# A change to a kernel

A Trainium2 kernel in raw Bass. Each change is traced through the code before it is run; then its result is given, and at the end why.

## The inputs

From the reference program:

~~~python
D_MODEL = 1024
BATCH = 1
SEQ = 256
DEPTH = 2
MIX_WIDTH = D_MODEL
RWKV_WIDTH = MIX_WIDTH // 2
HEAD_SIZE = 64
RWKV_HEADS = RWKV_WIDTH // HEAD_SIZE
DECAY_LORA = 64
AAA_LORA = 64
MV_LORA = 32
GATE_LORA = 128
RWKV_COLS = 3 * RWKV_WIDTH + DECAY_LORA + AAA_LORA + GATE_LORA
POOL_WIDTH = MIX_WIDTH - RWKV_WIDTH
POOL_WINDOWS = (2, 4, 8, 16)
POOL_GROUP = POOL_WIDTH // len(POOL_WINDOWS)
IN_COLS = RWKV_COLS + POOL_WIDTH
GN_EPS = 64e-5
NORM_EPS = 1e-6
N_KEYS = 128
N_EXPERTS = N_KEYS * N_KEYS
PEER_HEADS = 8
PEER_QDIM = 256
PEER_HALF = PEER_QDIM // 2
PEER_TOPK = 16
TOK_BLOCK = 128
N_A_LAYERS = DEPTH // 2
N_B_LAYERS = DEPTH - N_A_LAYERS
D_RNN = D_MODEL
LRU_HEADS = 4
LRU_BLOCK = D_RNN // LRU_HEADS
CONV_WIDTH = 4
LRU_C = 8.0
MLA_HEADS = 16
QK_NOPE = 64
QK_ROPE = 32
V_HEAD = 64
Q_LORA = 384
KV_LORA = 256
ROPE_THETA = 10000.0
Q_BLOCK = 128
ATTN_SCALE = 1.0 / math.sqrt(QK_NOPE + QK_ROPE)
N_EXPERTS_2 = N_KEYS * N_KEYS
PEER_HALF_2 = PEER_QDIM // 2
def setup_inputs(seed=0):
    out = dict(first_inputs(seed))
    for name, value in second_inputs(seed + 1).items():
        if name != "x":
            out[name + "_2"] = value
    return out
def setup_inputs(seed=0):
    import zlib
    import numpy as np
    out = dict(_drawn_inputs(seed))
    spreads = {}
    factors = {'ln1_g': 4.77,
     'w_up': 5.05,
     'a0': 3.014,
     'a_up': 3.254,
     'vres_down': 5.455,
     'vres_mu': 6.845,
     'vres_v0': 5.183,
     'vres_up': 5.301,
     'k_k': 43.416,
     'k_a': 4.692,
     'r_k': 3.383,
     'lnx_g': 23.485,
     'lnx_b': 21.514,
     'pool_scale': 5.471,
     'ln2_g': 3.833,
     'lnf_g': 3.636,
     'norm_mix_g_2': 2.712,
     'norm_ffn_g_2': 3.09,
     'lru_ba_2': 8.0,
     'lru_bx_2': 5.598,
     'kv_ada_b_2': 5.929,
     'kv_norm_g_2': 8.0,
     'mla_kv_latent_g_2': 7.328,
     'mla_q_latent_g_2': 8.0,
     'final_g_2': 7.761}
    for name, (base, spread) in spreads.items():
        noise = np.random.default_rng([zlib.crc32(name.encode()), seed]).standard_normal(out[name].shape)
        drawn = base * np.exp(spread * noise) if base else spread * noise
        out[name] = __import__('jax').numpy.asarray(drawn.astype(out[name].dtype))
    for name, factor in factors.items():
        out[name] = (out[name] * factor).astype(out[name].dtype)
    return out
~~~

## The kernel

This version passes the check below. Parts that the changes do not touch are left out, as marked.

~~~python
from contextlib import ExitStack, contextmanager
import numpy as np
import concourse.bass as bass
from concourse import mybir
F32 = mybir.dt.float32
F32R = mybir.dt.float32r
U32 = mybir.dt.uint32
I32 = mybir.dt.int32
ALU = mybir.AluOpType
ACT = mybir.ActivationFunctionType
AX = mybir.AxisListType
P = 128
T = 256
D = 1024
DC = D // P
# ... lines 16 to 20 left out
HEADS = 8
# ... lines 22 to 33 left out
SPL = 2
# ... lines 35 to 58 left out
SEGS = {}
# ... lines 60 to 72 left out
        for name, count in mix + [(f"q{l}", 16)]:
# ... lines 74 to 84 left out
TAKEN = {}
_e = 0
for _name in SEGS:
    TAKEN[_name] = _e
# ... lines 89 to 99 left out
FOLDS_BEFORE = [0, 0, 48, 96, 160]
# ... lines 101 to 103 left out
POOL_LOWERS = TT * STEPS // 2
ONES_AT = STEPS + PAIRS + 5
def by_pool(k):
    return k % 2 == 1 and k < TT * STEPS
SMALL = {"mix0": 64, "mix1": 128, "mix2": 144, "mix3": 176}
NORMS_BEFORE = {"out0": 1, "out1": 3, "lout": 6, "wo": 8}
HSPLIT = {"ffn0": 3, "ffn1": 6, "ffn2": 9, "ffn3": 13, "wo": 11}
EB = 4
# ... lines 112 to 117 stand in the diff
PRODUCTS = []
for _name in ("LT", "L", "L2T", "T1T", "T2T", "At", "Bt", "Kt", "Vt",
              "Z0", "X1", "XT1", "Z1", "X2", "XT2", "Gm", "Z2", "X3", "XT3", "Z3", "X4", "XT4", "Z4", "XT5",
              "XA", "U0", "RpT", "Q", "W", "Y"):
    PRODUCTS += [(_name, 0), (_name, 1)]
# ... lines 123 to 145 left out
class Seen:
    def __init__(self, eng, chain):
        self.eng, self.chain_sem, self.base, self.here = eng, chain, {}, None
    def __call__(self, sem, k=1):
# ... lines 150 to 152 left out
        else:
            i, per, got = self.here
            got[sem.name] = got.get(sem.name, 0) + k
            at = self.base.get(sem.name, 0) + got[sem.name]
            self.eng.wait_ge(sem, at if i is None else i * per[sem.name] + at)
# ... lines 158 to 162 left out
    def link(self, ins, sem=None):
        sem = sem or self.chain_sem
        ins.then_inc(sem, 1)
        self(sem)
# ... lines 167 to 176 left out
            self.base[s] = self.base.get(s, 0) + turns * k
def build(nc, x_in_dram, w_tiles, u_tiles, v_tiles, params, consts, lora, lru_w, mla_w, mla_uv, keys_t, pool_inv,
          positions, out):
    with ExitStack() as ctx:
        def sb(name, shape, dt=F32):
# ... lines 182 to 187 stand in the diff
        t_lo = sb("t_lo", [P, SPL, D], F32R)
# ... lines 189 to 194 stand in the diff
        mods = sb("mods", [P, 48])
        mod_kv = sb("mod_kv", [P, 16])
        gain = sb("gain", [P, DC])
        c_act = sb("c_act", [P, 2, DC])
        acc = sb("acc", [P, D])
# ... lines 200 to 202 left out
        ps = ctx.enter_context(nc.psum_tensor("ps", [P, 8, 512], F32))
        row_sums = lambda bank: ps[:, bank:bank + 3:2, 0:1].rearrange("p t one -> p (t one)")
        rinv_all = ps[:, 2, 0:T]
        ident, ones, head_ones, iota = (cst[:, k, :] for k in range(4))
        def pcol(name):
            a, n = PCOLS[name]
            return par[:, a:a + n]
        def carve(spec):
            at, got = 0, {}
# ... lines 212 to 238 left out
        wide = carve([("w", (DC, T))])["w"]
# ... lines 240 to 269 left out
        SC_SLOT = TK_SLOT - TT * 16 * P // T
        assert SC_SLOT > STEPS + PAIRS + 2 and TK_SLOT > LATE > SC_SLOT + 2 and (LATE + 1) % EB == 0 and KEYS - LATE == GROUPS + 1
        tk = carve([("w", (DC, T)), ("keys", (16, P)), ("q", (16, T)), ("gap", (SC_SLOT * T - 8192,)),
# ... lines 273 to 312 left out
        hi_done = sem("hi_done")
        lo_done = sem("lo_done")
# ... lines 315 to 317 left out
        tile_used = sem("tile_used")
        taken = sem("taken")
# ... lines 320 to 329 left out
        row_turned = sem("row_turned")
# ... lines 331 to 338 left out
        rinv_wide = sem("rinv_wide")
        lat_squares = sem("lat_squares")
        squares_added = sem("squares_added")
        lat_sums = sem("lat_sums")
        ms_ready = sem("ms_ready")
        root = sem("root")
# ... lines 345 to 350 stand in the diff
        lora_in = sem("lora_in")
        lora_mm = sem("lora_mm")
        dec_out = sem("dec_out")
        a_out = sem("a_out")
        gate_out = sem("gate_out")
        vres_mm = sem("vres_mm")
# ... lines 357 to 442 left out
        def _(sp):
# ... lines 444 to 450 left out
            for name, (first, count, source, s0) in SEGS.items():
                def load(n, j, k, i, name=name, source=source, s0=s0):
# ... lines 453 to 456 left out
                    else:
                        sp.wait_ge(lo_done, n - RAW + 1)
# ... lines 459 to 470 left out
                if name == "in0":
# ... lines 472 to 477 left out
                    for t in range(16):
                        if t < RAW:
                            sp.wait_ge(lo_done, count - RAW + t + 1)
# ... lines 481 to 493 left out
            for c in range(DC):
                sp.wait_ge(fin, c + 1)
                sp.dma_start(out[:, c, :], wide[:, c, :]).then_inc(out_done, 16)
            sp.wait_ge(out_done, 16 * DC)
        @block.gpsimd
        def _(pool):
# ... lines 500 to 508 left out
            def lower_halves(l):
                first = SEGS[f"u{l}"][0]
                for k in range(1, TT * STEPS, 2):
# ... lines 512 to 515 left out
                    pool.wait_ge(hi_done, j + 1)
                    pool.tensor_tensor(t_lo[:, j % SPL, :], raw[:, j % RAW, :], t_hi[:, j % SPL, :].bitcast(F32),
                                       ALU.subtract).then_inc(lo_by_pool, 1)
# ... lines 519 to 533 left out
            def moving_averages(l):
                zp, inv = rk["zp"], rk["inv"]
                pool.wait_ge(taken, TAKEN[f"in{l}"] + SEGS[f"in{l}"][1])
# ... lines 537 to 556 left out
                pool.tensor_tensor(rk["bonus"], rk["bonus"], rk["gate"], ALU.mult).then_inc(gate_bonus, 1)
            for l in range(4):
# ... lines 559 to 575 left out
                else:
                    pool.dma_start(ml["posi"].bitcast(I32), positions[0:1, :].broadcast_to([P, T])).then_inc(pos_in, 16)
# ... lines 578 to 581 left out
                    pool.dma_start(arena[:, a:a + 64 * P].rearrange("p (m k) -> p m k", k=P), mla_w).then_inc(small_in, 16)
                    pool.dma_start(ml["uv"], mla_uv).then_inc(small_in, 16)
                pool.wait_ge(h_split, DC * HSPLIT[f"ffn{l}"])
                pool.dma_start(tk["keys"], keys_t[l]).then_inc(keys_in, 16)
# ... lines 586 to 590 left out
        def _(act):
            seen = Seen(act, chains["act"])
            def upper(n, j, i, name):
                early = (FIRST if name == "in0" else FIRST + 16) // RAW
                turn = (j // RAW + 1 + early) if i is None else i + (j // RAW + 1 + early)
                act.wait_ge(loaded[j % RAW], turn * 16)
                if j >= SPL:
                    act.wait_ge(tile_used, n - SPL + 1)
                act.copy(t_hi[:, j % SPL, :], raw[:, j % RAW, :]).then_inc(hi_done, 1)
            def ahead(name):
                first = SEGS[name][0]
                upper(first, first, None, name)
# ... lines 603 to 617 stand in the diff
                    upper(n, j, i, name)
                    take_out(k, j % 2).then_inc(taken, 1)
                tiles_in_loops(act, first + 2, count - 2, step)
                for k in (count - 2, count - 1):
                    act.wait_ge(tile_used, first + k + 1)
                    take_out(k, (first + k) % 2).then_inc(taken, 1)
                    if then:
                        upper(first + k + 2, first + k + 2, None, then)
            def at(k):
                return bass.ds(k, 1) if not isinstance(k, int) else slice(k, k + 1)
            def square_of(c):
                act.activation(wide[:, c, :], x[:, c, :], ACT.Square).then_inc(squares, 1)
# ... lines 630 to 633 left out
            def norm(bank=2):
                seen(sumsq)
                act.activation(root_of_row, row_sums(bank), ACT.Sqrt, scale=1.0 / D, bias=eps[:, 0:1]).then_inc(root, 1)
            def modulate(shift):
                for c in range(DC):
                    seen(normed)
                    act.activation(h_hi[:, c, :], wide[:, c, :], ACT.Identity, bias=shift[:, c:c + 1]).then_inc(h_up, 1)
            def split_upper(ready):
                for c in range(DC):
                    seen(ready)
                    act.copy(h_hi[:, c, :], wide[:, c, :]).then_inc(h_up, 1)
            def rwkv(l):
# ... lines 646 to 650 left out
                def beside(p):
                    if p + s == 1:
                        act.wait_ge(taken, got + 1)
                        act.activation(rw[0:64, 12, :], rw[0:64, 12, :], ACT.Tanh).then_inc(lora_in, 1)
                    if p + s == 2:
                        act.wait_ge(taken, got + 2)
                        act.activation(rw[:, 13, :], rw[:, 13, :], ACT.Sigmoid).then_inc(lora_in, 1)
                    if 1 <= p <= 4:
                        g = p - 1
                        act.wait_ge(taken, got + s + p)
# ... lines 661 to 663 left out
                    if p == 3:
                        seen(lora_mm)
                        for g in range(G4):
                            ins = act.activation(rk["dec"][:, g, :], quarter(2, g), ACT.Sigmoid,
                                                 bias=pcol(f"w0{l}")[:, g:g + 1])
                        ins.then_inc(dec_out, 1)
                    elif p == 4:
                        for g in range(G4):
                            ins = act.activation(rk["a"][:, g, :], quarter(4, g), ACT.Sigmoid,
                                                 bias=pcol(f"a0{l}")[:, g:g + 1])
                        seen.link(ins, a_out)
                    elif p == 5:
                        for g in range(G4):
                            ins = act.activation(rk["kp"][:, g, :], rk["a"][:, g, :], ACT.Identity, bias=gain[:, g:g + 1],
                                                 scale=k_a[:, g:g + 1])
                        ins.then_inc(kp_in, 1)
                    elif p == 6:
                        if l:
                            seen(vres_mm)
                            for g in range(G4):
                                ins = act.activation(rk["R"][:, g, :], quarter(2, g), ACT.Sigmoid,
                                                     bias=pcol("vres_v0")[:, g:g + 1])
# ... lines 686 to 689 left out
                    elif p == 8:
                        seen(cum_ready)
                        act.activation(rk["Pc"], rk["A"], ACT.Exp, scale=-DECAY).then_inc(decays, 1)
# ... lines 693 to 695 left out
                    elif p == 10:
                        of = lambda b: b.rearrange("p g (c t) -> p (g c) t", t=CH)
                        act.wait_ge(decays, 3 * l + 2)
                        act.copy(of(rk["Pprev"])[:, :, 1:], of(rk["Pc"])[:, :, 0:CH - 1]).then_inc(decays, 1)
# ... lines 700 to 705 left out
                for k in range(count):
# ... lines 707 to 709 left out
                    act.wait_ge(tile_used, n + 1)
                    if 14 <= m < 18:
                        act.wait_ge(taken, got + k)
                        act.copy(rk["zp"][:, m - 14, 16:], ps[:, n % 2, 0:T]).then_inc(taken, 1)
# ... lines 714 to 720 left out
                act.copy(pairs(rk["bonus"]), ps[:, 2:4, :]).then_inc(bonus_out, 1)
# ... lines 722 to 725 left out
                for g in range(G4):
                    ins = act.activation(rk["bonus"][:, g, :], rk["bonus"][:, g, :], ACT.Identity,
                                         bias=pcol(f"lnx_b{l}")[:, g:g + 1])
# ... lines 729 to 732 left out
                for g in range(G4):
                    ins = act.activation(rk["gate"][:, g, :], rk["gate"][:, g, :], ACT.Identity,
                                         scale=pcol(f"lnx_g{l}")[:, g:g + 1])
                ins.then_inc(gate_gained, 1)
                seen(pool_mm)
                for g in range(G4):
                    act.activation(h_hi[:, 4 + g, :], pooled_sums(g), ACT.Identity,
                                   scale=pcol(f"pool_scale{l}")[:, g:g + 1]).then_inc(h_up, 1)
# ... lines 741 to 746 left out
                for c in range(G4):
                    seen(mix_ready)
                    act.copy(h_hi[:, c, :], wide[:, c, :]).then_inc(h_up, 1)
            def chunks(l):
                def out_of(name, k):
                    act.wait_ge(pe_blk, l * PAIR_STEPS + NTH[name, k] + 1)
                    act.copy(pair_at[k][name], pair_bank(NTH[name, k] % 8)).then_inc(blk_copied, 1)
# ... lines 754 to 756 left out
            def lru():
# ... lines 758 to 787 left out
                act.activation(sp[:, 1, :], sp[:, 1, :], ACT.Ln, bias=ones[:, 0:1]).then_inc(sp_b, 1)
                for k in range(count):
# ... lines 790 to 792 left out
                    act.wait_ge(tile_used, n + 1)
                    to = lr["rp"][:, k, 3:] if k < 8 else lr["gate"][:, k - 8, :]
                    act.copy(to, ps[:, n % 2, 0:T]).then_inc(taken, 1)
# ... lines 796 to 821 left out
                act.wait_ge(taken, got + 16)
                for c in range(DC):
                    act.activation(lr["gate"][:, c, :], lr["gate"][:, c, :], ACT.Gelu).then_inc(gelu_out, 1)
                ahead("lout")
                split_upper(mix_ready)
            def attention():
                pairs = lambda v, j: v[:, 2 * j:2 * j + 2, :].rearrange("p a t -> p (a t)")
                def take(to, bank):
                    seen(kv_mm)
                    act.copy(to, ps[:, bank, :]).then_inc(kv_out, 1)
# ... lines 832 to 841 left out
                def turned(h):
                    seen(pt_mm)
                    act.copy(ml["pT"][:, h % 2].rearrange("p a t -> p (a t)"), ps[:, 4 + h % 2, :]).then_inc(pt_out, 1)
                def attended(j):
                    seen(av_mm)
                    act.copy(h_hi[:, j, :], ps[:, 6, 0:T]).then_inc(av_up, 1)
# ... lines 848 to 851 left out
                for k in range(3):
                    if k == 0:
                        upper(first + 2, first + 2, None, "dq")
                    act.wait_ge(tile_used, first + k + 1)
                    act.copy(ml["cq"][:, k, :], ps[:, (first + k) % 2, 0:T]).then_inc(taken, 1)
# ... lines 857 to 886 left out
            def modulate_for(which, then):
                first = SEGS[then][0]
                if which == "mix0":
                    act.wait_ge(x_in, 16)
                    for c in range(DC):
                        square_of(c)
                    norm()
                    ahead(then)
                    modulate(mods[:, 0:8])
# ... lines 896 to 905 stand in the diff
                        squares_from(arena_free, 0)
                    else:
                        squares_from(x_new, DC * (0 if which == "mix1" else 2))
                    norm(4 if which == "mix2" else 2)
                    if which == "kv":
                        modulate(mod_kv[:, 0:8])
                    else:
                        modulate(mods[:, 0:8])
# ... lines 914 to 921 left out
            def weights(l, m):
                act.wait_ge(away_done, GROUPS * l + m + 1)
                for q in range(4):
                    t = 8 * m + 4 + q
                    ins = act.activation(hot_cols[m % 2][:, 4 + q, :], hot_cols[m % 2][:, 4 + q, :], ACT.Relu,
                                         bias=sel[:, 2, t:t + 1], scale=minus_w[:, 4 * m + q:4 * m + q + 1])
                ins.then_inc(weighted, 1)
            def tiles_and_hots(l):
# ... lines 930 to 932 left out
                for k in range(LATE, KEYS):
                    b = (first + k) % 2
                    if k + 2 < KEYS:
                        upper(first + k + 2, first + k + 2, None, name)
                    elif k + 2 == KEYS:
                        upper(below, below, None, f"v{l}")
                    else:
                        act.wait_ge(tile_used, first + k + 1)
                    act.activation(ps[:, b, 0:T], ps[:, b, 0:T], ACT.Gelu).then_inc(act_up, 1)
# ... lines 942 to 949 stand in the diff
                        act.copy(tk["sc"][:, tt, 4 * b:4 * b + 4, :].rearrange("p a k -> p (a k)"),
                                 ps[:, 2 + b, :]).then_inc(score_out, 1)
                name = f"u{l}"
                first = SEGS[name][0]
                def gelu(k):
                    act.wait_ge(taken, TAKEN[name] + k + 1)
                    act.activation(act_slot(k, None), act_slot(k, None), ACT.Gelu).then_inc(lifted, 1)
                for k in range(2, LATE + 2):
                    if k == SC_SLOT + 2:
                        seen(ranked)
                    act.wait_ge(tile_used, first + k - 1)
                    act.copy(act_slot(k - 2, None), by_quads(ps[:, (first + k) % 2, T:2 * T])).then_inc(copied, 1)
                    upper(first + k, first + k, None, name)
                    if k in (SOFT + 3, STEPS + SOFT + 3):
                        seen(sm_in)
                        act.activation(tk["e"][:, 2], tk["e"][:, 2], ACT.Exp).then_inc(sm_exp, 1)
# ... lines 966 to 978 left out
                def upper_gated(k, i, j):
                    act.copy(by_quads(wa_hi[:, j % 4, :]), act_slot(k, i)).then_inc(wah, 1)
# ... lines 981 to 987 left out
                act.wait_ge(tile_used, first + KEYS)
# ... lines 989 to 993 left out
            act.activation(c_act[:, 0, :], pcol("c0"), ACT.Silu).then_inc(c_ready, 1)
            act.activation(c_act[:, 1, :], pcol("c1"), ACT.Silu).then_inc(c_ready, 1)
            for l in range(4):
                if l == 3:
                    modulate_for("kv", "dkv")
                    attention()
                else:
                    modulate_for(f"mix{l}", ("in0", "in1", "lin")[l])
                    if l < 2:
                        rwkv(l)
# ... lines 1004 to 1010 stand in the diff
                    norm()
        @block.vector
        def _(dve):
            seen = Seen(dve, chains["dve"])
            link = seen.link
            tts, ts, stt, cp = dve.tensor_tensor, dve.tensor_scalar, dve.scalar_tensor_tensor, dve.tensor_copy
            def lower(n, j, name):
                dve.wait_ge(hi_done, n + 1)
                tts(t_lo[:, j % SPL, :], raw[:, j % RAW, :], t_hi[:, j % SPL, :].bitcast(F32),
                    ALU.subtract).then_inc(lo_done, 1)
            def ahead(name):
                first = SEGS[name][0]
                lower(first, first, name)
                lower(first + 1, first + 1, name)
            def lowers(name):
                first, count = SEGS[name][:2]
# ... lines 1027 to 1034 stand in the diff
                    dve.wait_ge(squares, DC * NORMS_BEFORE[name] + c + 1)
                    return tts(wide[:, 0, :], wide[:, 0, :], wide[:, c, :], ALU.add)
                for k in range(2, count):
                    lower(first + k, first + k, name)
# ... lines 1039 to 1052 stand in the diff
                if a >= 48:
                    return tts(mod_kv[:, a - 48:b - 48], ps[:, bank, a:b], pcol("kv_ada_b")[:, a - 48:b - 48], ALU.add)
                return tts(mods[:, a:b], ps[:, bank, a:b], bias[:, a:b], ALU.add)
            def modulation(l, groups, bank, turned):
                dve.wait_ge(row_turned, TURNED[l - 1] + turned)
                link(add_bias(l, groups, bank), mod_ready)
# ... lines 1059 to 1100 left out
            def fold_late(l, g, kc, i):
                at = FOLDS_BEFORE[l] * 8 + 64 * g + 16 * (kc // 2 + 1)
                dve.wait_ge(ada_in[kc % 2], at if i is None else i * 64 + at)
# ... lines 1104 to 1112 left out
            def inverse_root():
                seen(root)
                dve.reciprocal(rinv_of_row, root_of_row).then_inc(rinv_rows, 1)
            def scaled_by(to, g, c, done):
                stt(to[:, c, :], x[:, c, :], g[:, c:c + 1], rinv_all, ALU.mult, ALU.mult).then_inc(done, 1)
            def modulated(shift):
                def lower_of(c):
                    seen(h_up)
                    stt(h_lo[:, c, :], wide[:, c, :], shift[:, c:c + 1], h_hi[:, c, :].bitcast(F32), ALU.add, ALU.subtract)\
                        .then_inc(h_split, 1)
                for c in range(DC):
                    scaled_by(wide, gain, c, normed)
                    if c >= 2:
# ... lines 1126 to 1137 stand in the diff
                    dve.wait_ge(row_turned, TURNED[0] + 3)
                    link(add_bias(1, [2], 5))
                if then != "dq":
                    inverse_root()
                    seen(rinv_wide)
                modulated(shift)
                if then == "in1":
                    dve.wait_ge(row_turned, TURNED[0] + 4)
                    link(add_bias(1, [3], 5))
                if then != "dq":
                    lower(first + 1, first + 1, then)
            def split_lower():
                for c in range(DC):
                    seen(h_up)
                    tts(h_lo[:, c, :], wide[:, c, :], h_hi[:, c, :].bitcast(F32), ALU.subtract).then_inc(h_split, 1)
            def rwkv(l):
# ... lines 1154 to 1165 left out
                ts(gain[:, 0:4], pcol(f"k_a{l}"), -1.0, 1.0, ALU.mult, ALU.add).then_inc(omu_ready, 1)
# ... lines 1167 to 1171 left out
                def beside(p):
# ... lines 1173 to 1178 left out
                    elif p == 6:
                        seen(kp_in)
                        dve.wait_ge(taken, TAKEN[name] + s + 4)
                        link(tts(kp, kp, k_in, ALU.mult))
                    elif p == 7:
                        dve.wait_ge(taken, TAKEN[name] + s + 6)
                        reach(0)
                        reach(1)
                    elif p == 8:
                        dve.wait_ge(taken, TAKEN[name] + s + 8)
                        reach(2)
                        reach(3).then_inc(bonus_in, 1)
                    elif p == 9:
# ... lines 1192 to 1194 left out
                        cp(spread(rk["y"]), hn[:, 2, :].unsqueeze(2).broadcast_to([P, 2 * HEADS, CH])).then_inc(kk_inv, 1)
# ... lines 1196 to 1206 left out
                    elif p == 14:
                        tts(rk["B"], rk["B"], Pinv, ALU.mult)
                        if l:
                            seen(vres_out)
                            dve.wait_ge(taken, TAKEN[name] + s + 12)
# ... lines 1212 to 1217 left out
                for k in range(count):
# ... lines 1219 to 1223 left out
                    if not 14 <= m < 18:
                        m = min(m, 14)
                        seen(zm_done)
                        stt(rw[:, m, 1:], ps[:, n % 2, 0:T - 1], mu[:, m:m + 1], rw[:, m, 1:], ALU.mult, ALU.add)\
                            .then_inc(taken, 1)
# ... lines 1229 to 1231 left out
                dve.wait_ge(taken, TAKEN[name] + count)
# ... lines 1233 to 1288 left out
                def read_out(k):
                    cp(chunks_of(rk["y"], k), pair_bank(NTH["Y", k] % 8)).then_inc(state_out, 1)
# ... lines 1291 to 1306 left out
                for b in range(2):
                    seen(mean_mm)
                    stt(y[:, b], ps[:, 2 + b, :], -1.0 / 64, y[:, b], ALU.mult, ALU.add).then_inc(centred, 1)
                def pooled_lower(b):
                    seen(h_up, 2)
                    for g in (2 * b, 2 * b + 1):
                        stt(h_lo[:, 4 + g, :], pooled_sums(g), pcol(f"pool_scale{l}")[:, g:g + 1],
                            h_hi[:, 4 + g, :].bitcast(F32), ALU.mult, ALU.subtract).then_inc(h_split, 1)
                pooled_lower(0)
                seen(gate_gained)
                for b in range(2):
                    seen(var_in)
                    tts(y[:, b], y[:, b], halves(rk["gate"])[:, b], ALU.mult)
                seen(var_root)
                link(dve.reciprocal(hn[:, 2, :], hn[:, 1, :]))
                cp(spread(d1), hn[:, 2, :].unsqueeze(2).broadcast_to([P, 2 * HEADS, CH])).then_inc(var_inv, 1)
# ... lines 1323 to 1325 left out
                for b in range(2):
                    link(tts(y[:, b], y[:, b], ps[:, 2 + b, :], ALU.mult))
                    for g in (2 * b, 2 * b + 1):
                        tts(wide[:, g, :], rk["y"][:, g, :], rk["bonus"][:, g, :], ALU.add).then_inc(mix_ready, 1)
                for c in range(G4):
                    seen(h_up)
# ... lines 1332 to 1338 stand in the diff
                rp, xc, ig, tau, sp = (lr[n] for n in ("rp", "xc", "ig", "tau", "sp"))
                first, count = SEGS["lin"][:2]
                got = TAKEN["lin"]
                w = lambda k, c: pcol("conv_w")[:, 8 * k + c:8 * k + c + 1]
                def conv(c):
                    dve.wait_ge(taken, got + c + 1)
                    link(ts(xc[:, c, :], rp[:, c, 0:T], w(0, c), pcol("conv_b")[:, c:c + 1], ALU.mult, ALU.add))
                    for k in range(1, 4):
                        ins = stt(xc[:, c, :], rp[:, c, k:k + T], w(k, c), xc[:, c, :], ALU.mult, ALU.add)
# ... lines 1348 to 1350 left out
                def one_less(half):
# ... lines 1352 to 1354 left out
                    stt(tau[:, some, :], lr["sq"][:, some, :], 1.0, tau[:, some, :], ALU.add, ALU.mult).then_inc(beta_in, 1)
# ... lines 1356 to 1366 left out
                tts(sp[:, 0, :], sp[:, 0, :], pcol("lam"), ALU.max).then_inc(sp_a, 1)
# ... lines 1368 to 1391 left out
                for c in range(DC):
                    seen(gelu_out)
                    tts(wide[:, c, :], lr["gate"][:, c, :], lr["hs"][:, c, :], ALU.mult).then_inc(mix_ready, 1)
                modulation(2, [2, 3, 4, 5], 4, 6)
                split_lower()
            def attention():
# ... lines 1398 to 1435 left out
                dve.wait_ge(taken, TAKEN["dkv"] + 4)
# ... lines 1437 to 1442 left out
                dve.wait_ge(taken, TAKEN["dq"] + 3)
# ... lines 1444 to 1586 left out
            def gates(l):
# ... lines 1588 to 1599 left out
                def activated(k):
# ... lines 1601 to 1603 left out
                    tts(act_slot(k, None), by_quads(ps[:, b, 0:T]), act_slot(k, None), ALU.mult).then_inc(taken, 1)
                def gate(m):
                    dve.wait_ge(gates_t, GROUPS * l + m + 1)
                    dve.wait_ge(taken, TAKEN[name] + LATE + m + 1)
# ... lines 1608 to 1635 left out
            def experts_out(l):
# ... lines 1637 to 1639 left out
                def lower_gated(k, s, i, j):
                    dve.wait_ge(wah, k + (1 + KEYS * l))
                    tts(by_quads(wa_lo[:, j % 4, :]), act_slot(s, i), by_quads(wa_hi[:, j % 4, :].bitcast(F32)),
                        ALU.subtract).then_inc(wal, 1)
# ... lines 1644 to 1679 left out
                dve.wait_ge(tile_used, first + KEYS)
# ... lines 1681 to 1693 left out
            for l in range(4):
                if l == 3:
                    norm(pcol("kv_g"), mod_kv[:, 8:16], mod_kv[:, 0:8], "dkv")
                    attention()
                else:
                    if l == 0:
                        first_norm()
                    elif l == 1:
                        norm(pcol("mix_g1"), mods[:, 8:16], mods[:, 0:8], "in1")
                    else:
                        norm(pcol("mix_g2"), mods[:, 8:16], mods[:, 0:8], "lin")
                    if l < 2:
# ... lines 1706 to 1714 stand in the diff
                if l == 1:
                    inverse_root()
                    seen(rinv_wide)
                    for c in range(DC):
                        scaled_by(x, pcol("lnf_g"), c, arena_free)
                    seen(arena_free, DC)
                elif l == 3:
                    inverse_root()
                    seen(rinv_wide)
                    for c in range(DC):
                        scaled_by(wide, pcol("final_g"), c, fin)
        @block.tensor
        def _(pe):
            seen = Seen(pe, None)
            mm = pe.matmul
            def products(name, a=0, b=None, fresh=False, chunks=range(DC), midway=None):
                first, count = SEGS[name][:2]
                def step(n, j, k, i, fresh=False):
                    pe.wait_ge(lo_done if fresh else hi_done, n + 1)
                    if not (TAKEN[name] == 0 and i is None and k < 2):
                        pe.wait_ge(taken, k + (TAKEN[name] - 1))
                    o = ps[:, j % 2, 0:T]
                    hi = t_hi[:, j % SPL, :].rearrange("p (c m) -> p c m", c=DC)
                    lo = t_lo[:, j % SPL, :].rearrange("p (c m) -> p c m", c=DC)
                    for m, c in enumerate(chunks):
                        if fresh:
                            if midway and m == 2:
                                midway()
                            seen(h_split)
                        mm(o, hi[:, c, :], h_hi[:, c, :], start=(m == 0), stop=False)
                        mm(o, hi[:, c, :], h_lo[:, c, :], start=False, stop=False)
                        if fresh:
                            ins = mm(o, lo[:, c, :], h_hi[:, c, :], start=False, stop=(m == DC - 1))
                    if not fresh:
                        pe.wait_ge(lo_done, n + 1)
                        for c in range(DC):
                            ins = mm(o, lo[:, c, :], h_hi[:, c, :], start=False, stop=(c == DC - 1))
                    ins.then_inc(tile_used, 1)
                if fresh and TAKEN[name] == 0:
                    step(first, first, 0, None, True)
                    step(first + 1, first + 1, 1, None)
                    a = 2
                elif fresh:
                    step(first, first, 0, None, True)
                    a = 1
                in_loops(pe, name, a, b or count, step)
            def merged(l, a, b):
                name, first = f"u{l}", SEGS[f"u{l}"][0]
                def step(n, j, k, i):
                    pe.wait_ge(hi_done, n + 1)
                    pe.wait_ge(taken, k + (TAKEN[name] - 1))
                    hi = t_hi[:, j % SPL, :].rearrange("p (c m) -> p c m", c=DC)
                    lo = t_lo[:, j % SPL, :].rearrange("p (c m) -> p c m", c=DC)
# ... lines 1768 to 1770 left out
                    if by_pool(j - first):
                        at = POOL_LOWERS * l + (j - first) // 2 + 1
                        pe.wait_ge(lo_by_pool, at if i is None else i * 2 + at)
                    else:
                        pe.wait_ge(lo_done, n + 1)
                    for c in range(DC):
                        ins = mm(ps[:, j % 2, 0:T], lo[:, c, :], h_hi[:, c, :], start=False, stop=(c == DC - 1))
                    ins.then_inc(tile_used, 1)
# ... lines 1779 to 1794 left out
            def spread_rows():
                seen(rinv_rows)
                for tt in range(TT):
                    ins = pe.transpose(ps[:, 2, tt * P:(tt + 1) * P], rinv_of_row[:, tt:tt + 1].broadcast_to([P, P]), ident)
                ins.then_inc(rinv_wide, 1)
            def keep_clock(n, bank):
                for _ in range(n):
                    mm(ps[:, bank, 0:T], ident, cst[:, 0:2, :].rearrange("p a k -> p (a k)"), start=True, stop=True)
            def squares_of_out(name):
                seen(squares_added)
                for c in (0, 6, 7):
                    if c:
                        pe.wait_ge(squares, DC * NORMS_BEFORE[name] + c + 1)
                    for tt in range(TT):
                        ins = mm(ps[:, 2 + 2 * tt, 0:1], wide[:, c, tt * P:(tt + 1) * P], ones[:, 0:1], start=(c == 0),
                                 stop=(c == DC - 1))
                seen.skip(squares, DC)
                ins.then_inc(sumsq, 1)
# ... lines 1813 to 1823 left out
            def by_token(src, bank, ready=None):
                for g in range(G4):
                    if ready and g % 2 == 0:
                        seen(ready)
                    for tt in range(TT):
                        at = tt * HEADS + 2 * g
# ... lines 1830 to 2015 left out
            def attention():
# ... lines 2017 to 2058 left out
                def attend(j):
                    pe.wait_ge(pt_out, 2 * j + 2)
                    if j:
                        pe.wait_ge(h_split, DC * HSPLIT["wo"] + j)
# ... lines 2063 to 2094 left out
                for j in range(AH // 2):
                    if j + 1 < AH // 2:
                        scores(j + 1)
                    if j in (0, 2, 4):
                        queries_up(2 * (j // 2 + 1), 7, (9, 14, 15)[j // 2])
                    if j >= 1:
                        attend(j - 1)
                    turn_weights(2 * j)
# ... lines 2103 to 2110 stand in the diff
                    for b in range(4):
                        if tt:
                            seen(score_out)
                        for k in range(4):
                            hp = 4 * b + k
                            ins = mm(ps[:, 2 + b, k * P:(k + 1) * P], tk["q"][:, hp, tt * P:(tt + 1) * P],
                                     tk["keys"][:, hp, :], start=True, stop=True)
# ... lines 2118 to 2129 left out
                def gate(m):
# ... lines 2131 to 2146 left out
                def step(n, j, k, i):
                    pe.wait_ge(hi_done, n + 1)
# ... lines 2149 to 2158 left out
                    pe.wait_ge(lo_done, n + 1)
# ... lines 2160 to 2162 left out
                    ins.then_inc(tile_used, 1)
# ... lines 2164 to 2189 left out
            for l in range(4):
# ... lines 2191 to 2204 left out
                    lru()
                else:
                    attention()
                name = ("out0", "out1", "lout", "wo")[l]
                if l < 2:
# ... lines 2210 to 2220 stand in the diff
                    spread_rows()
def _by_chunk(a, n):
    a = np.asarray(a)
    return np.moveaxis(a.reshape(*a.shape[:-1], n, P), -1, 0)
def _tiles(w, pad=0):
# ... lines 2226 to 2340 left out
~~~

## The check

Each version is built for the chip and then run in the instruction-level simulator with its race detector on. The run must end, and the outputs must be finite and agree with the reference within bounds. A version can fail by a data race, a semaphore race, a deadlock, NaN or inf, wrong values, a read of memory that it has not written, or a refusal by the build. The simulator fills memory that was never written with NaN and refuses most reads of bytes that still belong to an earlier tile.

## Change 1, to the kernel above

~~~diff
--- before.py
+++ after.py
@@ -112,6 +112,8 @@
 POOL_FROM, POOL_TO = 2, 4
 GATE_BANKS = [4, 6]
 GROUPS = T // 8
+TQ = T + 4
+GAINED_AT = 18176
 LRU_BANKS = [2, 4, 6, 2]
 POOL_BANK = 4
 NCONST = 14
@@ -182,6 +184,9 @@
             return ctx.enter_context(nc.sbuf_tensor(name, shape, dt))
         def sem(name):
             return ctx.enter_context(nc.semaphore(name))
+        with nc.sbuf_tensor("below_gained", [P, GAINED_AT], F32), \
+                nc.sbuf_tensor("gained", [P, 2, DC, TQ], F32R) as gained:
+            pass
         arena = sb("arena", [P, KEYS * T])
         raw = sb("raw", [P, RAW, D])
         t_hi = sb("t_hi", [P, SPL, D], F32R)
@@ -189,6 +194,9 @@
         x = sb("x", [P, DC, T])
         h_both = sb("h_both", [P, DC, 2, T], F32R)
         h_hi, h_lo = h_both[:, :, 0, :], h_both[:, :, 1, :]
+        g_hi, g_lo = gained[:, 0], gained[:, 1]
+        q_bias = arena[:, GAINED_AT + 2 * DC * TQ:GAINED_AT + 2 * DC * TQ + 16]
+        q_rinv = arena[:, GAINED_AT + 2 * DC * TQ + 16:GAINED_AT + 2 * DC * TQ + 16 + T]
         mark = sb("mark", [P, 1])
         par = sb("par", [P, NPAR])
         cst = sb("cst", [P, 4, P])
@@ -345,6 +353,9 @@
         normed = sem("normed")
         h_up = sem("h_up")
         h_split = sem("h_split")
+        g_up = sem("g_up")
+        g_split = sem("g_split")
+        q_scaled = sem("q_scaled")
         arena_free = sem("arena_free")
         omu_ready = sem("omu_ready")
         zm_done = sem("zm_done")
@@ -603,15 +614,20 @@
                 upper(first + 1, first + 1, None, name)
             def uppers_and_squares(name, then):
                 first, count = SEGS[name][:2]
+                def gained_and_square(c):
+                    act.wait_ge(taken, TAKEN[name] + c + 1)
+                    if c == 0:
+                        act.activation(g_hi[:, :, T:T + 2], mods[:, 24:32].unsqueeze(2).broadcast_to([P, DC, 2]), ACT.Identity)
+                    act.activation(g_hi[:, c, 0:T], x[:, c, :], ACT.Identity, scale=gain[:, c:c + 1]).then_inc(g_up, 1)
+                    square_of(c)
                 for k in range(2, count):
                     upper(first + k, first + k, None, name)
                     if k >= 3:
-                        act.wait_ge(taken, TAKEN[name] + k - 2)
-                        square_of(k - 3)
+                        gained_and_square(k - 3)
                 upper(first + count, first + count, None, then)
                 for c in range(count - 3, count):
-                    act.wait_ge(taken, TAKEN[name] + c + 1)
-                    square_of(c)
+                    gained_and_square(c)
+                upper(first + count + 1, first + count + 1, None, then)
             def project(name, take_out, then=None):
                 first, count = SEGS[name][:2]
                 def step(n, j, k, i):
@@ -896,10 +912,6 @@
                 elif which == "mix3":
                     ahead(then)
                     modulate(mods[:, 0:8])
-                elif which.startswith("ffn"):
-                    norm()
-                    upper(first + 1, first + 1, None, then)
-                    modulate(mods[:, 24:32])
                 else:
                     ahead(then)
                     if which == "mix2":
@@ -942,8 +954,23 @@
                     if k - LATE + 1 < GROUPS:
                         distances(l, k - LATE + 1)
                         weights(l, k - LATE + 1)
+            def queries(l):
+                name = f"q{l}"
+                first, count = SEGS[name][:2]
+                for k in range(count):
+                    n, b = first + k, (first + k) % 2
+                    if k + 2 < count:
+                        upper(n + 2, n + 2, None, name)
+                    if k == 0:
+                        norm()
+                    seen(q_scaled)
+                    act.activation(tk["q"][:, k, :], ps[:, b, 0:T], ACT.Identity, bias=q_bias[:, k:k + 1]).then_inc(taken, 1)
+                    if k < DC:
+                        seen(normed)
+                        act.activation(h_hi[:, k, :], wide[:, k, :], ACT.Identity, bias=mods[:, 24 + k:25 + k]).then_inc(h_up, 1)
+                    if k + 2 >= count:
+                        upper(n + 2, n + 2, None, f"u{l}")
             def peer(l):
-                project(f"q{l}", lambda k, b: act.copy(tk["q"][:, at(k), :], ps[:, b:b + 1, 0:T]), f"u{l}")
                 for tt in range(TT):
                     for b in range(4):
                         seen(score_mm)
@@ -1004,7 +1031,7 @@
                     else:
                         lru()
                 uppers_and_squares(("out0", "out1", "lout", "wo")[l], f"q{l}")
-                modulate_for(f"ffn{l}", f"q{l}")
+                queries(l)
                 peer(l)
                 if l % 2:
                     squares_from(x_new, DC * l)
@@ -1027,8 +1054,15 @@
                 tiles_in_loops(dve, first + 2, count - 2, lambda n, j, k, i: lower(n, j, name))
             def at(k):
                 return bass.ds(k, 1) if not isinstance(k, int) else slice(k, k + 1)
-            def add_products(name, gate, then):
+            def add_products(name, gate, g, then):
                 first, count = SEGS[name][:2]
+                link(stt(gain[:, :], mods[:, 32:40], 1.0, g, ALU.add, ALU.mult))
+                def gained_lower(c):
+                    seen(g_up)
+                    if c == 0:
+                        tts(g_lo[:, :, T:T + 2], mods[:, 24:32].unsqueeze(2).broadcast_to([P, DC, 2]), g_hi[:, :, T:T + 2].bitcast(F32), ALU.subtract)
+                    stt(g_lo[:, c, 0:T], x[:, c, :], gain[:, c:c + 1], g_hi[:, c, 0:T].bitcast(F32), ALU.mult,
+                        ALU.subtract).then_inc(g_split, 1)
                 def take_out(k, b):
                     return stt(x[:, k, :], ps[:, b, 0:T], gate[:, k:k + 1], x[:, k, :], ALU.mult, ALU.add)
                 def add_square(c):
@@ -1039,14 +1073,42 @@
                     take_out(k - 2, (first + k) % 2).then_inc(taken, 1)
                     if k >= 5:
                         link(add_square(k - 4))
+                    if k >= 3:
+                        gained_lower(k - 3)
                 for k in (count - 2, count - 1):
                     dve.wait_ge(tile_used, first + k + 1)
                     take_out(k, (first + k) % 2).then_inc(taken, 1)
                     if k == count - 2:
                         lower(first + count, first + count, then)
+                        gained_lower(k - 1)
                         link(add_square(4))
                         add_square(5).then_inc(squares_added, 1)
-                dve.wait_ge(taken, TAKEN[name] + count)
+                gained_lower(count - 2)
+                gained_lower(count - 1)
+                lower(first + count + 1, first + count + 1, then)
+            def queries(l):
+                name = f"q{l}"
+                first, count = SEGS[name][:2]
+                def lower_of(c):
+                    seen(h_up)
+                    stt(h_lo[:, c, :], wide[:, c, :], mods[:, 24 + c:25 + c], h_hi[:, c, :].bitcast(F32), ALU.add,
+                        ALU.subtract).then_inc(h_split, 1)
+                for k in range(count):
+                    n, b = first + k, (first + k) % 2
+                    if k == 0:
+                        lower(n + 2, n + 2, name)
+                        inverse_root()
+                        seen(rinv_wide)
+                        link(cp(q_rinv, rinv_all))
+                    dve.wait_ge(tile_used, n + 1)
+                    cp(q_bias[:, k:k + 1], ps[:, b, T:T + 1])
+                    tts(ps[:, b, 0:T], ps[:, b, 0:T], q_rinv, ALU.mult).then_inc(q_scaled, 1)
+                    if k and k + 2 < count:
+                        lower(n + 2, n + 2, name)
+                    if k < DC:
+                        scaled_by(wide, gain, k, normed)
+                    if 1 <= k <= DC:
+                        lower_of(k - 1)
             def add_bias(l, groups, bank):
                 bias = pcol(f"ada_b{l}")
                 a, b = 8 * groups[0], 8 * groups[-1] + 8
@@ -1126,12 +1188,12 @@
                         lower_of(c - 2)
                 lower_of(DC - 2)
                 lower_of(DC - 1)
-            def norm(g, scale, shift, then, begun=False):
+            def norm(g, scale, shift, then):
                 first = SEGS[then][0]
                 if then == "dq":
                     ahead(then)
                     modulation(3, [0, 1], 5, IN_NORM[3])
-                elif not begun:
+                else:
                     lower(first, first, then)
                 link(stt(gain[:, :], scale, 1.0, g, ALU.add, ALU.mult))
                 if then == "in1":
@@ -1332,7 +1394,7 @@
                     tts(h_lo[:, c, :], wide[:, c, :], h_hi[:, c, :].bitcast(F32), ALU.subtract).then_inc(h_split, 1)
                 if l == 0:
                     dve.wait_ge(row_turned, 6)
-                    add_bias(0, [4, 5], 6)
+                    link(add_bias(0, [4, 5], 6))
                 else:
                     modulation(1, [4, 5], 6, 6)
             def lru():
@@ -1706,9 +1768,8 @@
                         rwkv(l)
                     else:
                         lru()
-                add_products(("out0", "out1", "lout", "wo")[l], mods[:, 16:24], f"q{l}")
-                norm(pcol(f"ffn_g{l}"), mods[:, 32:40], mods[:, 24:32], f"q{l}", begun=True)
-                lowers(f"q{l}")
+                add_products(("out0", "out1", "lout", "wo")[l], mods[:, 16:24], pcol(f"ffn_g{l}"), f"q{l}")
+                queries(l)
                 choose(l)
                 gates(l)
                 experts_out(l)
@@ -2103,8 +2164,35 @@
                     turn_weights(2 * j + 1)
                 late_sums(3, 6, 8, 7)
                 attend(AH // 2 - 1)
-            def peer(l):
-                products(f"q{l}", fresh=True)
+            def queries(l, out_name):
+                name = f"q{l}"
+                first, count = SEGS[name][:2]
+                for k in range(count):
+                    n = j = first + k
+                    pe.wait_ge(hi_done if k else lo_done, n + 1)
+                    pe.wait_ge(taken, k + (TAKEN[name] - 1))
+                    o = ps[:, j % 2, 0:T + 2]
+                    hi = t_hi[:, j % SPL, :].rearrange("p (c m) -> p c m", c=DC)
+                    lo = t_lo[:, j % SPL, :].rearrange("p (c m) -> p c m", c=DC)
+                    for c in range(DC):
+                        if k == 0:
+                            seen(g_split)
+                        mm(o, hi[:, c, :], g_hi[:, c, 0:T + 2], start=(c == 0), stop=False)
+                        mm(o, hi[:, c, :], g_lo[:, c, 0:T + 2], start=False, stop=False)
+                        if k == 0:
+                            ins = mm(o, lo[:, c, :], g_hi[:, c, 0:T + 2], start=False, stop=(c == DC - 1))
+                    if k:
+                        if k == 1:
+                            spread_rows()
+                        pe.wait_ge(lo_done, n + 1)
+                        for c in range(DC):
+                            ins = mm(o, lo[:, c, :], g_hi[:, c, 0:T + 2], start=False, stop=(c == DC - 1))
+                    ins.then_inc(tile_used, 1)
+                    if k == 0:
+                        squares_of_out(out_name)
+                seen(h_split, DC)
+            def peer(l, out_name):
+                queries(l, out_name)
                 pe.wait_ge(keys_in, 16 * (l + 1))
                 pe.wait_ge(taken, TAKEN[f"q{l}"] + 16)
                 for tt in range(TT):
@@ -2210,11 +2298,7 @@
                     products(name, fresh=True, chunks=(4, 5, 6, 7, 0, 1, 2, 3), midway=lambda: return_and_sums(l))
                 else:
                     products(name, fresh=True)
-                squares_of_out(name)
-                keep_clock(1, 7)
-                spread_rows()
-                keep_clock(3, 7)
-                peer(l)
+                peer(l, name)
                 if l % 2:
                     for c in range(DC):
                         row_squares(c)
~~~

### Trace

1. The diff, hunk by hunk.
- Constants `TQ = 260`, `GAINED_AT = 18176`.
- A temporary pair `below_gained`/`gained`, released before `arena`; views `g_hi`, `g_lo` (F32R), and `q_bias`, `q_rinv` in `arena`.
- Semaphores `g_up`, `g_split`, `q_scaled`.
- ACT `uppers_and_squares`: writes `g_hi` and lifts q tile 1. The `ffn` branch goes and `queries(l)` replaces `project`.
- DVE `add_products`: `gain`, `g_lo`, lower of q1. A new `queries`; `norm` loses `begun`; one `add_bias` gets a `link`.
- PE: `queries(l, out_name)` on banks 0/1, columns 0:258. It absorbs `squares_of_out` and `spread_rows`; `keep_clock` on bank 7 goes.

2. Addresses. `gained` takes 2*8*260 = 4160 words after 18176, so it ends at 22336. `q_bias` ends at 22352 and `q_rinv` at 22608. `arena` is the first lasting allocation after the pair is released, so a stack allocator puts it at the same base. `wide` is 0..2048, `keys` 2048..4096 and `q` 4096..8192, so none touches `gained`. Whether the allocator forbids a handle after its context ends is not shown in the printed lines; the use is by address.

3. Is something in those bytes still live when `g_hi` is first written? ACT waits `taken >= TAKEN[name] + 1`. That needs out tile 0, hence all eight `h_split` of the mixer, hence the end of its elementwise chain. Pool's bonus product feeds that chain. Pool's `keys` DMA goes elsewhere. The mixer layouts and the staging of the modulation weights are in lines left out, so a DMA destination there cannot be excluded.

4. First readers of the new bytes. ACT writes the tail `g_hi[:, :, T:T + 2]` for all eight chunks just before the chunk-0 activation that increments `g_up`. ACT is strict FIFO, and the increment sits on the later instruction. DVE does `seen(g_up)` and then writes the `g_lo` tail before its first `g_split`. PE reads 0:258 after `seen(g_split)`, so columns 258..259 are never read. All bytes read are written, under F32R names by ACT or DVE.

5. `gain` and `mods`. `link(stt(gain...))` precedes every `taken` of the out segment, so ACT's `scale=gain` is ordered. It reads `mods[:, 32:40]` straight after the mixer. At l = 0 that was an unlinked `add_bias(0, [4, 5], 6)`, and the Trainium skill warns that consecutive DVE operations do not make a read after a write safe. The hunk `link(add_bias(0, [4, 5], 6))` closes that. Layers 1 and 2 use `modulation`, which links. Layer 3's late groups are in left-out lines, but its gate `mods[:, 16:24]` was already needed at this same place. Shift `24:32` is now read earlier: l = 1 links group 3 in `norm`, l = 2 links groups 2..5. The l = 0 write is left out.

6. Does the out loop deadlock? DVE k = 3: lower(3), take_out(1), then `gained_lower(0)`, which needs ACT's gained 0. ACT does that at its k = 3, after upper(3), and it needs taken 1, given by DVE at k = 2. Middle, k = 5: `add_square(1)` needs square 1, done by ACT at k = 4; `gained_lower(2)` follows ACT's k = 5, which needs taken 3, given at DVE k = 4. Tail, DVE k = 6: take_out(6), then lower(q0), which needs ACT's upper(q0), needing only tile out6. Then `gained_lower(5)`: ACT needs taken 6, already given. `add_square(5)` needs square 5, following on ACT. After take_out(7) come `gained_lower(6)` and `(7)`. Lower(q1) needs upper(q1), which ACT issues after gained 7 and `tile_used` of out7. Chunks 0..7 each occur once. Each DVE re-read of `x[:, c]` follows `g_up`, whose ACT instruction waited for that very `taken`.

7. PE, k = 0. It waits lo_done of q0 and `taken >= TAKEN - 1`, so out6 has left the same-parity bank. It then consumes eight `g_split`, and the stop falls at c = 7. `squares_of_out` waits `squares_added` and square 8, which do not depend on q1. k = 1 waits `taken >= TAKEN`, so out7 has left its bank. Its upper products run, then `spread_rows` waits `rinv_rows`.

8. Is there a ring through `spread_rows`? DVE queries k = 0 first lowers q2, needing ACT's upper(q2), which waits `tile_used` of q0 only. ACT then runs `norm()` on `sumsq`, issued by PE before k = 1. Root, reciprocal, PE's transposes, `rinv_wide`, then DVE copies `q_rinv` under `link`. No participant waits for tile q1 before this. The ring is open.

9. Middle trip, k = 5. DVE waits tile q5, copies the bias, scales, and lowers q7. Lower(q7) needs ACT's upper(q7), issued at ACT k = 5 after ACT's k = 4 work: `q_scaled` 5 and `normed` 5, both issued at DVE k = 4. DVE then gives `normed` 6 and waits `h_up` 5, which ACT gave at k = 4. PE's q7 waits `taken` through q5 and lo q7. Progress holds. At k = 8 `lower_of(7)` follows ACT's k = 7. Last trips: k = 13 lowers q15; k = 14 and 15 lift u0 and u1 on ACT, each after `tile_used` of q14 and q15. Lowers cover q0..q15 once each.

10. PSUM. The output is 258 fp32 columns, inside one bank. DVE's in-place multiply has one PSUM and one SBUF input, respecting the Trainium skill's limit of one PSUM tensor input for a VectorE instruction; `q_rinv` exists for that. PE rewrites a bank only after ACT's `taken`, which follows `q_scaled`. Bank 2 holds `rinv_all` until `scaled_by` 7; the scores write there after `seen(h_split, DC)` and all q `taken`. Banks 2 and 4 for the sums are used as before.

11. Old `h_hi` and `wide`. ACT rewrites `h_hi` after `sumsq`, behind all out products; DVE rewrites `wide` after `rinv_wide`, behind PE's reads of chunks 0, 6 and 7, and chunks 1..5 were read by DVE before `squares_added`. Both are ordered.

12. Semaphores. `h_split`, `h_up`, `normed`, `squares` and `sumsq` keep their counts for each layer's FFN norm (8, 8, 8, 8, 1), so `HSPLIT` and `NORMS_BEFORE` hold. Pool's key DMA waits the q-phase `h_split`, and PE waits `keys_in` only after its own queries, so no ring forms. `taken` changes owner from DVE to ACT at q0; ACT's increment follows `q_scaled`, issued after DVE's last out `taken`, so increments do not mix.

13. Values. With gain = (1+scale)·g, q = rinv·W(gain·x) + W·shift. Column T of `o` is W·shift, copied before the scaling that touches only 0:T. ACT adds it per output row. The `h_hi`/`h_lo` for u are formed as before: `wide` plus shift, split.

14. Weighing. No fault follows from the printed lines. The riskiest access is `g_hi` written over mixer memory; `act.wait_ge(taken, TAKEN[name] + c + 1)` closes it against the engines. What remains is the released handle and unseen DMA destinations in the arena. The forecast is that the version passes.

Verdict before the run: it passes the check (chance of passing: 77 in 100).

### Result

The version passed the check. It also gave the right result on a Trainium2 chip.

## Why change 1 passed

A near version failed with a data race:

~~~text
RaceCondition: Single-core race (core 0)
READ(mods) without proper synchronization with prior op WRITE(mods) which is DVE instruction #202, but this READ is only synchronized with DVE instructions through #197.
Prior Instruction I-9220 : DVE TensorTensor wait:S[row_turned]>=6 out=[dt.float32@mods_set+32:[[48, 128], [1, 16]]] in=[dt.float32@ps_set+3104:[[4096, 128], [1, 16]], dt.float32@par_set+48:[[481, 128], [1, 16]]] op=AluOpType.add 
[cut]
~~~

From that version to this one:

~~~diff
--- before.py
+++ after.py
@@ -1395,5 +1395,5 @@
                 if l == 0:
                     dve.wait_ge(row_turned, 6)
-                    add_bias(0, [4, 5], 6)
+                    link(add_bias(0, [4, 5], 6))
                 else:
                     modulation(1, [4, 5], 6, 6)
~~~

The easiest place to break was the early read of `mods[:, 32:40]`. Change 1 moves the FFN gain computation out of `norm`, which ran after the whole out segment, to the first instruction of `add_products`: `link(stt(gain[:, :], mods[:, 32:40], 1.0, g, ALU.add, ALU.mult))`. At layer 0 the preceding printed work is `add_bias(0, [4, 5], 6)`, which writes columns 32 to 47 of `mods`.

The near version left that write without an increment. Its message names this write: a DVE TensorTensor add, `wait:S[row_turned]>=6`, output `mods` +32, 16 wide, DVE #202, while the read was ordered only through #197. The reader is cut off; likely it is the moved `stt`. The only differing line, `link(add_bias(0, [4, 5], 6))`, puts an increment on the write and makes DVE wait for it.

The rule comes from the message and from the Trainium skill's VectorE page: order on the DVE queue does not make a same-engine read after write safe. Before the change the unlinked write was harmless because the reader came later, after the out products and linked squares and after `dve.wait_ge(taken, TAKEN[name] + count)`, which waited on later DVE increments. This version also gave the right result on the chip; the near version's behaviour there is not run.

The trace in hindsight. The forecast was right. Step 5 decided it: it found the unlinked `add_bias(0, [4, 5], 6)` in front of the moved gain read and closed it with the new `link`, the very line the near version lacks. Step 14 nevertheless ranked `g_hi` over mixer memory as riskiest.

Steps 2, 3 and 5 rested in part on left-out lines: the released handle and later slots, staging DMA destinations, and the layer 0 write of `mods[:, 24:32]`. The pass settles the handle for the build and shows no race reported on the others in the simulator; the chip run gave right values.

To carry over. When a change moves a VectorE read earlier, find the last VectorE write of those bytes on every layer's branch and check that it is followed by a completion wait or an explicit drain; queue order alone does not suffice.
